# A change to a kernel

A Trainium2 kernel in raw Bass. Each change is traced through the code before it is run; then its result is given, and at the end why.

## The inputs

From the reference program:

~~~python
D_MODEL = 1024
BATCH = 1
SEQ = 512
DEPTH = 1
CHUNK = 64
Q_BLOCK = 128
HEAD_DIM = 64
N_HEADS_SPARSE = 8
N_HEADS_SB = 8
W_SPARSE = N_HEADS_SPARSE * HEAD_DIM
W_SB = N_HEADS_SB * HEAD_DIM
N_IDX_HEADS = 8
IDX_DIM = 64
INDEX_TOPK = 256
N_BUCKETS = 32
MAX_DISTANCE = 128
D_FF = -(-8 * D_MODEL // (3 * 256)) * 256
RMS_EPS = 1e-6
IN_SIZES = (W_SPARSE, W_SPARSE, W_SPARSE,
            N_IDX_HEADS * IDX_DIM, IDX_DIM, N_IDX_HEADS,
            W_SB, W_SB, W_SB,
            D_MODEL, D_MODEL)
IN_WIDTH = sum(IN_SIZES)
kernel_name = 'hybrid_dsa_stickbreaking_block'
_drawn_inputs = setup_inputs
def setup_inputs(seed: int = 0) -> dict:
    key = jax.random.key(seed)
    ks = jax.random.split(key, 16)
    f32 = jnp.float32
    def w(k, shape, fan_in):
        return jax.random.normal(k, shape, f32) * fan_in ** -0.5
    def gain(k):
        return 1.0 + 0.05 * jax.random.normal(k, (DEPTH, D_MODEL), f32)
    return {
        'x': jax.random.normal(ks[0], (BATCH, SEQ, D_MODEL), f32),
        'w_in': w(ks[1], (DEPTH, D_MODEL, IN_WIDTH), D_MODEL),
        'w_branch_sparse': w(ks[2], (DEPTH, W_SPARSE, D_MODEL), W_SPARSE),
        'w_branch_sb': w(ks[3], (DEPTH, W_SB, D_MODEL), W_SB),
        'w_out': w(ks[4], (DEPTH, D_MODEL, D_MODEL), D_MODEL),
        'w_gate_up': w(ks[5], (DEPTH, D_MODEL, 2 * D_FF), D_MODEL),
        'w_down': w(ks[6], (DEPTH, D_FF, D_MODEL), D_FF),
        'g_pre_mix': gain(ks[7]),
        'g_post_mix': gain(ks[8]),
        'g_pre_ffn': gain(ks[9]),
        'g_post_ffn': gain(ks[10]),
        'rel_bias': 0.5 * jax.random.normal(ks[11], (N_BUCKETS, N_HEADS_SPARSE), f32),
    }
def setup_inputs(seed=0):
    import zlib
    import numpy as np
    out = dict(_drawn_inputs(seed))
    spreads = {}
    factors = {}
    for name, (base, spread) in spreads.items():
        noise = np.random.default_rng([zlib.crc32(name.encode()), seed]).standard_normal(out[name].shape)
        drawn = base * np.exp(spread * noise) if base else spread * noise
        out[name] = __import__('jax').numpy.asarray(drawn.astype(out[name].dtype))
    for name, factor in factors.items():
        out[name] = (out[name] * factor).astype(out[name].dtype)
    return out
~~~

## The kernel

This version passes the check below. Parts that the changes do not touch are left out, as marked.

~~~python
import math
from contextlib import ExitStack
import numpy as np
import concourse.bass as bass
from concourse import mybir
F32 = mybir.dt.float32
F32R = mybir.dt.float32r
ACT = mybir.ActivationFunctionType
ALU = mybir.AluOpType
P = 128
D, S = 1024, 512
KC = D // P
TB = S // P
HD = 64
HEADS = 8
PAIRS = HEADS // 2
# ... lines 17 to 20 left out
EPS = 1e-6
BUCKETS, MAX_DISTANCE = 32, 128
W = HEADS * HD
COL_QA, COL_KA, COL_VA, COL_QI = 0, W, 2 * W, 3 * W
COL_KI = 4 * W
COL_QB = COL_KI + HD + HEADS
COL_KB, COL_VB = COL_QB + W, COL_QB + 2 * W
# ... lines 28 to 35 stand in the diff
T_GA = T_QKA + 2 * PAIRS
T_GB = T_GA + KC
T_BR = T_GB + KC
T_OUT = T_BR + KC
T_UP = T_OUT + KC
T_DOWN = T_UP + 2 * FC
T_END = T_DOWN + FC
PACK = {4: 0, 3: 512, 1: 896, 2: 1024}
TRI = 1280
ALL = 2 * HEADS
FILL = T_BR - T_FILL
GATES = T_GA - T_FILL
READ = PAIRS + 2
LAST = 4
REPLACED = -3.4e38
OUTSIDE = -3.0e38
MASKED = -1.0e30
FIRST_FILL = 16
STEPS = (5, 8, 1)
ROUNDS = TOPK // 8
FIRST_ROUNDS = 11
def fill_range(i, part):
    first = FIRST_FILL + i * sum(STEPS) + sum(STEPS[:part])
# ... lines 59 to 61 left out
def t5_bucket(rel):
    half = BUCKETS // 2
# ... lines 64 to 69 left out
def bias_runs():
    runs = []
    for e in range(383):
        b = t5_bucket(e - 255)
        if runs and runs[-1][0] == b:
            runs[-1][2] = e + 1
        else:
# ... lines 77 to 83 stand in the diff
        return ctx.enter_context(nc.semaphore(name))
    top = [0]
    def sb(name, cols, dt=F32, rows=P):
        shape = [rows] + (list(cols) if isinstance(cols, (list, tuple)) else [cols])
        t = nc.alloc_sbuf_tensor_at(name, shape, dt, offset=base + top[0])
        top[0] += -(-int(np.prod(shape[1:])) * 4 // 32) * 32
        return t
    base = -(-nc.sbuf_base // 512) * 512
    h_hi, h_lo = sb("h_hi", [KC, S], F32R), sb("h_lo", [KC, S], F32R)
    raw = sb("raw", [4, 1024])
    w_hi, w_lo = sb("w_hi", [2, 1024], F32R), sb("w_lo", [2, 1024], F32R)
    ident = sb("ident", P)
    big_ident = sb("big_ident", P, F32R)
    neg_tri = sb("neg_tri", [2, P], F32R)
    rel_in_rows = sb("rel_in_rows", HEADS, rows=BUCKETS)
    sumsq, var, std, rstd = (sb(n, 4 * TB) for n in ("sumsq", "var", "std", "rstd"))
    max8 = sb("max8", [3, 8])
    w_tok = sb("w_tok", [TB, HEADS])
    row_max, neg_max, p_sum, p_inv = (sb(n, [2, TB]) for n in ("row_max", "neg_max", "p_sum", "p_inv"))
    rel_t = sb("rel_t", BUCKETS, rows=HEADS)
    rel_far = sb("rel_far", 1, rows=HEADS)
    top[0] = zone1 = -(-top[0] // 512) * 512
# ... lines 106 to 110 left out
    zone2 = top[0]
    e_buf = sb("e_buf", [2, TRI])
    a_hi, a_lo = sb("a_hi", TRI, F32R), sb("a_lo", TRI, F32R)
    q_twice, k_both = sb("q_twice", [2, S], F32R), sb("k_both", [2, S], F32R)
    q_lo = sb("q_lo", [2, S], F32R)
    v_both = sb("v_both", [2, TB, P], F32R)
    att_rest, att_out = sb("att_rest", S, rows=HD), sb("att_out", S)
    bias_mask = sb("bias_mask", TRI)
    toeplitz = sb("toeplitz", [2, 2 * P])
# ... lines 120 to 139 stand in the diff
    ends = sb("ends", TRI)
    top[0] = zone1
    wo_hi, wo_lo = sb("wo_hi", [LAST, D], F32R), sb("wo_lo", [LAST, D], F32R)
    wu_hi, wu_lo = sb("wu_hi", [2, D], F32R), sb("wu_lo", [2, D], F32R)
    top[0] = zone1
    wd_hi, wd_lo = sb("wd_hi", [LAST, D], F32R), sb("wd_lo", [LAST, D], F32R)
    top[0] = zone1
# ... lines 147 to 152 left out
    top[0] = zone2
    m_hi, m_lo = sb("m_hi", [KC, S], F32R), sb("m_lo", [KC, S], F32R)
    x1 = sb("x1", [TB, D])
    end = max(end, top[0])
    ps = ctx.enter_context(nc.psum_tensor("ps", [P, 8, 512], F32))
    flat = ps[:, :, :].rearrange("p b n -> p (b n)")
    def bank(b, cols=512):
        return ps[:, b, 0:cols]
    Z = [2 * 512, 5 * 512]
    def fill_slot(k):
        return (w3_hi, w3_lo, 0) if k % 3 == 2 else (w_hi, w_lo, k % 3)
    def z(s, a, b):
        return flat[:, Z[s] + a:Z[s] + b]
    f_dram = nc.dram_tensor("f_dram", (HEADS, 384), F32, kind="Internal").ap()
# ... lines 167 to 174 stand in the diff
    acc_free = sem("acc_free")
    squared, var_done, root_done, inverse_done = (
        sems(*(f"{n}{k}" for k in range(4))) for n in ("squared", "var_done", "root_done", "inverse_done"))
    x_normed, block_turned, h_hi_done, h_lo_done = sems("x_normed", "block_turned", "h_hi_done", "h_lo_done")
# ... lines 179 to 186 stand in the diff
    v_done, va_kept, vb_kept = sems("v_done", "va_kept", "vb_kept")
    qk_hi_done, q_lo_done, k_lo_done = sems("qk_hi_done", "q_lo_done", "k_lo_done")
    v_hi_done, v_lo_done, scores_done = sems("v_hi_done", "v_lo_done", "scores_done")
    out_done, o_hi_done, o_lo_done = sems("out_done", "o_hi_done", "o_lo_done")
    att_rest_done, att_out_done = sems("att_rest_done", "att_out_done")
    ends_done, keep_done, beta_done, scan_done = sems("ends_done", "keep_done", "beta_done", "scan_done")
    a_hi_done, a_lo_done = sems("a_hi_done", "a_lo_done")
    bias_mask_done, logits_done, neg_max_done, exp_done = sems("bias_mask_done", "logits_done", "neg_max_done", "exp_done")
    p_inv_done, probs_done, probs_turned = sems("p_inv_done", "probs_done", "probs_turned")
    sigmoid_done, gated, mixed, summed = sems("sigmoid_done", "gated", "mixed", "summed")
    m_hi_done, m_lo_done = sems("m_hi_done", "m_lo_done")
    silu_done, act_done, d_hi_done, d_lo_done = sems("silu_done", "act_done", "d_hi_done", "d_lo_done")
    out_rows = out[0].rearrange("(t p) d -> p t d", p=P)
    x_rows = x[0].rearrange("(t p) d -> p t d", p=P)
    win = w_in[0].rearrange("(c p) n -> p c n", p=P)
    wup = w_gate_up[0].rearrange("(c p) n -> p c n", p=P)
    wbr = [w_branch_sparse[0].rearrange("(c p) n -> p c n", p=P),
           w_branch_sb[0].rearrange("(c p) n -> p c n", p=P)]
    block = ctx.enter_context(nc.Block())
    def at(i, n=1):
# ... lines 207 to 216 stand in the diff
            if not isinstance(d, int) or d >= 1:
                sp.wait_ge(raw_in, d * 32)
            if first:
                first(d, j)
            for u in range(2):
                dst, s = src(raw[:, at((d % 2) * 2 + u), :], j, u)
                sp.dma_start(dst, s).then_inc(raw_in, 16)
        def cols(w, first, step_j, step_u):
            def src(dst, j, u):
                return dst.rearrange("p o (c n) -> p (o c) n", c=KC), w[:, :, at(first + j * step_j + u * step_u, P)]
            return src
# ... lines 228 to 241 stand in the diff
            d2 = dst.rearrange("p o (s n) -> p (o s) n", s=2)
            rows = w_in[0][at((2 * j + u) * P, P), :]
            return d2, rows[:, COL_VA:COL_VA + 2 * (COL_VB - COL_VA)].rearrange(
                "p (s n) -> p s n", s=2)[:, :, 0:W]
        loop(T_V, KC // 2, v_rows)
        sp.wait_ge(f_out, 1)
        sp.dma_start(f_dram, f_bias[:, :]).then_inc(f_out, 16)
        pair(T_FILL // 2, 1, heads_b)
        sp.wait_ge(f_out, 17)
        sp.dma_start(f_copies, f_dram.unsqueeze(1).to_broadcast([HEADS, P, 384])).then_inc(f_out, 16)
        def toeplitz_rows(j):
            if j >= 2:
                sp.wait_ge(bias_mask_done, j - 1)
# ... lines 255 to 258 left out
        sp.wait_ge(f_out, 33)
# ... lines 260 to 282 left out
        def rows(w):
# ... lines 284 to 300 left out
        for t in range(TB - 1):
            sp.wait_ge(y_done[t // 2], t % 2 + 1)
            sp.dma_start(out_rows[:, t, :], x1[:, t, :]).then_inc(stored, 16)
        for n in range(2):
            sp.wait_ge(y_done[n], 3 - n)
            half = slice(n * 512, (n + 1) * 512)
            sp.dma_start(out_rows[:, TB - 1, half], x1[:, TB - 1, half]).then_inc(stored, 16)
        sp.wait_ge(stored, 16 * (TB + 1))
    @block.tensor
    def _(pe):
        mm = nc.tensor.matmul
        def weights(t):
            pe.wait_ge(w_hi_done, t + 1)
            pe.wait_ge(w_lo_done, t + 1)
        def chunk_mms(acc, slot, c, first, last, a_hi_, a_lo_, hi=w_hi, lo=w_lo):
# ... lines 316 to 320 left out
        def proj_part(acc, slot, c0, c1, hi=w_hi, lo=w_lo):
            for c in range(c0, c1):
                ins = chunk_mms(acc, slot, c, c == 0, c == KC - 1, h_hi[:, c, :], h_lo[:, c, :], hi, lo)
            return ins
        def proj_blocks(i, t0, t1):
            hi, lo = (w_hi, w_lo) if i < 2 else (wu_hi, wu_lo)
            for c in range(KC):
# ... lines 328 to 338 stand in the diff
                    ins = mm(bank(2 * t + n), a[:, t * P:(t + 1) * P], w[:, slot, n * 512:(n + 1) * 512],
                             start=first and p == 0, stop=last and p == 2)
            return ins
        def token_tile(slot, act_hi_, act_lo_, first, last, order=range(TB), before=None, signal=None):
            for i, t in enumerate(order):
# ... lines 344 to 349 left out
        def block_by_block(end, hi, lo, acts, ready, before=None, lead=LAST):
            steps = [(t, i) for part in ((0, lead), (lead, LAST)) for t in range(2) for i in range(*part)]
            for t, i in steps + [(t, i) for t in range(2, TB) for i in range(LAST)]:
# ... lines 353 to 355 left out
                if before:
                    before(t, i)
                ins = token_block(t, i, *acts[i], False, i == LAST - 1, hi, lo)
                if t == TB - 1:
                    ins.then_inc(tile_done, 1)
# ... lines 361 to 367 stand in the diff
            ins.then_inc(block_turned, 1)
# ... lines 369 to 432 stand in the diff
        pe.wait_ge(idx_relu, HEADS)
        for c in range(KC):
            weights(T_V + c)
            ins = token_tile(c % 2, h_hi[:, c, :], h_lo[:, c, :], c == 0, c == KC - 1,
                             order=(1, 2, 3, 0) if c == 0 else range(TB), before=v_banks if c == 0 else None,
                             signal=v_done if c == KC - 1 else None)
            ins.then_inc(tile_done, 1)
        def fill(first, end):
            for s in range(first, end):
                k, c = s // KC, s % KC
                if c == 0:
# ... lines 444 to 446 left out
                    else:
                        pe.wait_ge(acc_free, READ + k - 1)
                hi, lo, slot = fill_slot(k)
                ins = proj_part(bank(k % 2), slot, c, c + 1, hi, lo)
                if c == KC - 1:
                    ins.then_inc(tile_done, 1)
# ... lines 453 to 559 left out
        def down(c, u, first, order=range(TB), before=None):
# ... lines 561 to 576 left out
    def _(sc):
        run = nc.scalar.activation
        def split(d, u):
            sc.wait_ge(raw_in, d * 32 + 32)
            if not isinstance(d, int) or d >= 1:
                sc.wait_ge(tile_done, d * 2 + (u - 1))
            run(w_hi[:, at(u), :], raw[:, at((d % 2) * 2 + u), :], ACT.Copy).then_inc(w_hi_done, 1)
# ... lines 584 to 586 left out
        def split_qk(i):
            g, h = i // 2, i % 2
            r = slice(HD * h, HD * h + HD)
            sc.wait_ge(acc_free, 2 * g + (PAIRS + 2))
            if i >= 2:
                sc.wait_ge(scores_done, i - 1)
            run(q_twice[r, h, :], proj[r, 2 * g, :], ACT.Copy).then_inc(qk_hi_done, 1)
            run(k_both[r, h, :], proj[r, 2 * g + 1, :], ACT.Copy).then_inc(qk_hi_done, 1)
            o = slice(HD - HD * h, P - HD * h)
            run(q_twice[o, h, :], proj[r, 2 * g, :], ACT.Copy).then_inc(qk_hi_done, 1)
        def split_v(g):
# ... lines 598 to 601 left out
            first = (g * P + W) % (2 * W)
            run(v_both[:, :, :, 0:HD], v_tok[:, :, first:first + P].rearrange("p t (h d) -> p h t d", h=2),
                ACT.Copy).then_inc(v_hi_done, 1)
        def square(k, t, src, dst):
            run(dst, src, ACT.Square, accum_out=sumsq[:, k * TB + t:k * TB + t + 1]).then_inc(squared[k], 1)
        def root(k, t):
            i = slice(k * TB + t, k * TB + t + 1)
            sc.wait_ge(var_done[k], t + 1)
            run(std[:, i], var[:, i], ACT.Sqrt).then_inc(root_done[k], 1)
# ... lines 611 to 652 stand in the diff
        for h in range(HEADS):
            s = h % 2
            sc.wait_ge(idx_scores, h + 1)
            if h >= 2:
# ... lines 657 to 663 stand in the diff
        for c in range(KC - 1):
            split((T_V + c + 2) // 2, c % 2)
        for t in range(TB):
            if t == TB - 1:
                split(T_FILL // 2, 1)
            sc.wait_ge(*((v_done, t + 1) if t < TB - 1 else (tile_done, T_V + KC)))
            run(v_tok[:, t, 0:W], bank(2 * t), ACT.Copy).then_inc(va_kept, 1)
            run(v_tok[:, t, W:2 * W], bank(2 * t + 1), ACT.Copy).then_inc(vb_kept, 1)
        split_v(0)
        nc.scalar.preload_act_table(ACT.Sigmoid)
        def split_fill(k):
            hi, _, slot = fill_slot(k)
            sc.wait_ge(raw_in, (T_FILL + k) // 2 * 32 + 32)
            sc.wait_ge(tile_done, T_FILL + k - 2)
            run(hi[:, slot, :], raw[:, (T_FILL + k) % 4, :], ACT.Copy).then_inc(w_hi_done, 1)
        def tile_end(k):
            sc.wait_ge(tile_done, T_FILL + k + 1)
            slot = k + 2 if k < GATES else k - GATES
# ... lines 682 to 687 left out
            run(proj[:, slot, :], bank(k % 2), ACT.Copy,
                scale=HD ** -0.5 if k < GATES and k % 2 == 0 else 1.0).then_inc(acc_free, 1)
# ... lines 690 to 813 left out
        for u in range(2):
            sc.wait_ge(tile_done, T_UP + u + 1)
            run(w_hi[:, u, :], raw[:, (T_UP + u) % 4, :], ACT.Copy).then_inc(w_hi_done, 1)
            if u == 0:
                run(silu[:, 0, :], bank(0), ACT.Silu).then_inc(silu_done, 1)
        sc.wait_ge(tile_done, T_UP + 3)
        run(silu[:, 1, :], bank(2), ACT.Silu).then_inc(silu_done, 1)
# ... lines 821 to 830 left out
        for i in range(LAST):
            c = FC - LAST + i
            sc.wait_ge(raw_in, (T_DOWN + c) // 2 * 32 + 32)
            run(wd_hi[:, i, :], raw[:, (T_DOWN + c) % 4, :], ACT.Copy).then_inc(w_hi_done, 1)
            run(h_hi[:, i, :], act[:, c, :], ACT.Copy).then_inc(d_hi_done, 1)
        nc.scalar.preload_act_table(ACT.Sqrt)
        for t in range(TB):
            square_sum(3, t, T_END, TB - 1)
            root(3, t)
# ... lines 840 to 855 stand in the diff
        def split_qk(i, tiles):
            g, h = i // 2, i % 2
            r = slice(HD * h, HD * h + HD)
            gp.wait_ge(w_lo_done, tiles)
            gp.wait_ge(q_lo_done, i + 2)
            gp.wait_ge(qk_hi_done, 3 * i + 1)
            nc.gpsimd.tensor_tensor(q_lo[r, h, :], proj[r, 2 * g, :], q_twice[r, h, :], sub).then_inc(q_lo_done, 1)
            gp.wait_ge(q_lo_done, i + 3)
        def split_v(g):
            gp.wait_ge(v_hi_done, g + 1)
            first = (g * P + W) % (2 * W)
            nc.gpsimd.tensor_tensor(v_both[:, :, :, HD:P], v_tok[:, :, first:first + P].rearrange("p t (h d) -> p h t d", h=2),
                                    v_both[:, :, :, 0:HD], sub).then_inc(v_lo_done, 1)
        def rest_out(i):
            r, chunk = slice(HD * (i % 2), HD * (i % 2) + HD), (i // 2 + PAIRS) % KC
            gp.wait_ge(o_hi_done, i + 1)
            nc.gpsimd.tensor_tensor(o_lo[r, chunk, :], att_out[r, :], o_hi[r, chunk, :], sub).then_inc(o_lo_done, 1)
            gp.wait_ge(o_lo_done, i + 1)
        def bias_and_mask(j):
            gp.wait_ge(toep_in[j % 2], j // 2 * 16 + 16)
            if j:
                gp.wait_ge(logits_done, j)
            else:
                gp.wait_ge(mask_done, 1)
            for b in (3, 2, 0, 1):
                a, near = PACK[b + 1], max(b - 1, 0) * P
                end_ = (b + 1) * P
                skip = 2 * P - (end_ - near)
# ... lines 884 to 899 stand in the diff
        ins.then_inc(f_out, 1)
        for u in range(2):
            split(T_V // 2, u)
        gp.wait_ge(qk_hi_done, 1)
        gp.wait_ge(w_lo_done, T_V + 2)
        for h in range(2):
            if h:
                gp.wait_ge(q_lo_done, h)
            nc.gpsimd.memset(q_lo[HD - HD * h:P - HD * h, h, :].bitcast(F32), 0.0).then_inc(q_lo_done, 1)
        gp.wait_ge(q_lo_done, 2)
# ... lines 910 to 914 left out
        def split_fill(k):
            hi, lo, slot = fill_slot(k)
            gp.wait_ge(w_hi_done, T_FILL + k + 1)
            nc.gpsimd.tensor_tensor(lo[:, slot, :], raw[:, (T_FILL + k) % 4, :], hi[:, slot, :], sub).then_inc(w_lo_done, 1)
# ... lines 919 to 927 left out
        for i in range(ALL):
            first, end = fill_range(i, 0)
# ... lines 930 to 962 left out
        gp.wait_ge(d_lo_done, 4 * LAST)
        for i in range(LAST):
            t = T_END - LAST + i
            gp.wait_ge(w_hi_done, t + 1)
            nc.gpsimd.tensor_tensor(wd_lo[:, i, :], raw[:, t % 4, :], wd_hi[:, i, :], sub).then_inc(w_lo_done, 1)
        for t, cols in ((0, D), (1, D), (TB - 1, 512)):
            gp.wait_ge(y_normed, TB + t + 1)
            nc.gpsimd.tensor_tensor(x1[:, t, 0:cols], x1[:, t, 0:cols], y_buf[:, t, 0:cols], ALU.add).then_inc(y_done[0], 1)
    @block.vector
    def _(ve):
        stt, tt, ts = nc.vector.scalar_tensor_tensor, nc.vector.tensor_tensor, nc.vector.tensor_scalar
        sub = ALU.subtract
        def variance(k, t):
            i = slice(k * TB + t, k * TB + t + 1)
            ve.wait_ge(squared[k], t + 1)
            ts(var[:, i], sumsq[:, i], 1.0 / D, EPS, ALU.mult, ALU.add).then_inc(var_done[k], 1)
        def inverse(k, t):
            i = slice(k * TB + t, k * TB + t + 1)
            ve.wait_ge(root_done[k], t + 1)
            nc.vector.reciprocal(rstd[:, i], std[:, i]).then_inc(inverse_done[k], 1)
            ve.wait_ge(inverse_done[k], t + 1)
        def scale_rows(k, t, dst, src, gain):
# ... lines 985 to 1032 stand in the diff
            for b in (3, 2, 1):
                a, n = PACK[b + 1], (b + 1) * P
                src, w = relu_buf[:, h % 2, a:a + n], w_tok[:, b, h:h + 1]
                if h == 0:
                    ins = ts(score[:, a:a + n], src, w, None, ALU.mult)
                else:
# ... lines 1039 to 1042 left out
        def k_rest(i):
# ... lines 1044 to 1046 left out
            tt(k_both[o, h, :], proj[r, 2 * g + 1, :], k_both[r, h, :], sub).then_inc(k_lo_done, 1)
# ... lines 1048 to 1052 left out
        for b in range(TB):
            last = PACK[b + 1] + (b + 1) * P - 1
# ... lines 1055 to 1220 left out
        for i in range(LAST):
            c = FC - LAST + i
            ve.wait_ge(d_hi_done, c + 1)
            tt(h_lo[:, i, :], act[:, c, :], h_hi[:, i, :], sub).then_inc(d_lo_done, 1)
# ... lines 1225 to 1232 left out
        for n in range(2):
            half = slice(n * 512, (n + 1) * 512)
            stt(y_buf[:, t, half], bank(2 * t + n), rstd[:, i:i + 1], g_out_row[:, half], ALU.mult, ALU.mult).then_inc(y_normed, 1)
        ve.wait_ge(y_normed, 2 * TB + 1)
        half = slice(512, D)
        tt(x1[:, t, half], x1[:, t, half], y_buf[:, t, half], ALU.add).then_inc(y_done[1], 1)
    ctx.close()
_INS = ["x", "w_in", "w_branch_sparse", "w_branch_sb", "w_out", "w_gate_up", "w_down",
        "g_pre_mix", "g_post_mix", "g_pre_ffn", "g_post_ffn", "rel_bias"]
def kernel(**inputs):
    import concourse.bacc as bacc
# ... lines 1244 to 1249 stand in the diff
        args.append(nc.dram_tensor(f"in_{name}", a.shape, mybir.dt.from_np(a.dtype), kind="ExternalInput").ap())
    args.append(nc.dram_tensor("out", (1, S, D), F32, kind="ExternalOutput").ap())
    build(nc, *args)
    return run_bass_kernel_spmd(nc, [arrays], core_ids=[0]).results[0]["out"]
~~~

## The check

Each version is built for the chip and then run in the instruction-level simulator with its race detector on. The run must end, and the outputs must be finite and agree with the reference within bounds. A version can fail by a data race, a semaphore race, a deadlock, NaN or inf, wrong values, a read of memory that it has not written, or a refusal by the build. The simulator fills memory that was never written with NaN and refuses most reads of bytes that still belong to an earlier tile. The race detector takes semaphore waits and drains, with what follows from them, as order. Queue order serves between TensorE's matmuls and transposes, except in the row-tile case below; on another engine it does not order a compute instruction's write after an earlier compute instruction's read, whatever the distance. It also counts as data races, when nothing orders them, two engines on one PSUM bank and 32-partition quadrant, reads included; two matmuls from different row tiles of one tiling mode into one bank and quadrant; and two Pool instructions in which different Q7 cores both read or both write the same 16 partitions, the cores being counted from each operand's start partition. A wait on an engine's compute instruction covers its earlier compute instructions. Most reads of SBUF or PSUM bytes last written under another tensor's name are refused, padding included.

## Change 1, to the kernel above

~~~diff
--- before.py
+++ after.py
@@ -28,8 +28,13 @@
 COL_GA = COL_QB + 3 * W
 COL_GB = COL_GA + D
 KW = HD + HEADS
-T_QI = 0
-T_QKB = T_QI + PAIRS
+QI_FIRST = 3
+WQ = QI_FIRST * P + KW
+XW = S + WQ
+FIRST = XW + 4
+WARM = 14
+T_QI3 = 1
+T_QKB = T_QI3 + 1
 T_V = T_QKB + 2
 T_FILL = T_V + KC
 T_QKA = T_FILL + 6
@@ -77,7 +82,7 @@
             runs.append([b, e, e + 1])
     runs[-1][2] = 384
     return runs
-def build(nc, x, w_in, w_branch_sparse, w_branch_sb, w_out, w_gate_up, w_down,
+def build(nc, first, x, w_in, w_branch_sparse, w_branch_sb, w_out, w_gate_up, w_down,
           g_pre_mix, g_post_mix, g_pre_ffn, g_post_ffn, rel_bias, out):
     ctx = ExitStack()
     def sem(name):
@@ -120,20 +125,23 @@
     w3_hi, w3_lo = sb("w3_hi", [1, 1024], F32R), sb("w3_lo", [1, 1024], F32R)
     end = top[0]
     top[0] = zone2
-    x_in = sb("x_in", [TB, D])
+    sq = sb("sq", [2, S])
+    sq_sum = sb("sq_sum", S)
+    sum_hi, sum_lo = sb("sum_hi", S, F32R), sb("sum_lo", S, F32R)
+    rstd_all, ki_f, wi_t = sb("rstd_all", S), sb("ki_f", S), sb("wi_t", S)
     qi_twice, qi_lo = sb("qi_twice", [HEADS, S], F32R), sb("qi_lo", [HEADS, S], F32R)
     ki_both, ki_hi = sb("ki_both", S, F32R), sb("ki_hi", S, F32R)
     end = max(end, top[0])
-    top[0] = zone2
-    wi_t = sb("wi_t", S)
-    top[0] = zone1 + 4 * (16 * S + TB * 1024)
-    kw_raw = sb("kw_raw", [KC, KW])
-    kw_hi, kw_lo = sb("kw_hi", [KC, KW], F32R), sb("kw_lo", [KC, KW], F32R)
-    relu_buf = sb("relu_buf", [2, TRI])
-    x_square = sb("x_square", D)
-    g_in, one_row = sb("g_in", D, rows=1), sb("one_row", P, rows=1)
+    top[0] = zone1
+    xf = sb("xf", [KC, 1024])
+    var_all, std_all, w_scale = sb("var_all", S), sb("std_all", S), sb("w_scale", S)
+    ones = sb("ones", P, F32R)
     tri_f = sb("tri_f", [2, P])
     f_bias, zeros8 = sb("f_bias", 384, rows=HEADS), sb("zeros8", 384, rows=HEADS)
+    top[0] = zone1 + 4 * (16 * S + TB * 1024)
+    wq_hi, wq_lo = sb("wq_hi", [KC, S], F32R), sb("wq_lo", [KC, S], F32R)
+    top[0] = zone1 + 4 * (16 * S + TB * 1024)
+    relu_buf = sb("relu_buf", [2, TRI])
     top[0] = heads_out
     keep_buf = sb("keep_buf", TRI)
     top[0] = heads_out + 4 * KC * S
@@ -167,8 +175,16 @@
     f_copies = nc.dram_tensor("f_copies", (HEADS, P, 384), F32, kind="Internal").ap()
     def sems(*names):
         return [sem(n) for n in names]
-    x_in_got, x1_in = sems(*(f"x_in_got{t}" for t in range(TB))), sems(*(f"x1_in{t}" for t in range(TB)))
-    small_in, first_in, kw_in = sems("small_in", "first_in", "kw_in")
+    x1_in = sems(*(f"x1_in{t}" for t in range(TB)))
+    small_in, first_in = sem("small_in"), sems(*(f"first_in{c}" for c in range(KC)))
+    xg_hi_done, xg_lo_done, wq_hi0_done, wq_hi_done, wq_lo_done = sems(
+        "xg_hi_done", "xg_lo_done", "wq_hi0_done", "wq_hi_done", "wq_lo_done")
+    chunk_done, x_squared, squares_added, sum_hi_done, sum_lo_done = sems(
+        "chunk_done", "x_squared", "squares_added", "sum_hi_done", "sum_lo_done")
+    sum_spread, var_spread, std_spread, rstd_spread = sems("sum_spread", "var_spread", "std_spread", "rstd_spread")
+    x_scaled, x_scaled_gp, xn_hi_done, xn_lo_done = sems("x_scaled", "x_scaled_gp", "xn_hi_done", "xn_lo_done")
+    scale_kept, scale_squared, ki_scaled, wi_kept, qi_lo_done = sems(
+        "scale_kept", "scale_squared", "ki_scaled", "wi_kept", "qi_lo_done")
     g_mix_in, g_ffn_in, g_out_in, wsb_in = sems("g_mix_in", "g_ffn_in", "g_out_in", "wsb_in")
     f_out, stored, toep_in = sem("f_out"), sem("stored"), sems("toep_in0", "toep_in1")
     raw_in, w_hi_done, w_lo_done, tile_done = sems("raw_in", "w_hi_done", "w_lo_done", "tile_done")
@@ -179,8 +195,8 @@
     block_done, y_normed, x1_done = sems("block_done", "y_normed", "x1_done")
     y_done = sems("y_done0", "y_done1")
     const, const_gp, const_ve, tri_in = sems("const", "const_gp", "const_ve", "tri_in")
-    small_turned, far_kept, small_kept, gain_spread = sems("small_turned", "far_kept", "small_kept", "gain_spread")
-    kw_hi_done, kw_lo_done, kw_done, wi_done, w_tok_done = sems("kw_hi_done", "kw_lo_done", "kw_done", "wi_done", "w_tok_done")
+    small_turned, far_kept, small_kept = sems("small_turned", "far_kept", "small_kept")
+    wi_done, w_tok_done = sems("wi_done", "w_tok_done")
     ki_hi_done, ki_halves_done, qi_hi_done, qi_lo_zeroed = sems("ki_hi_done", "ki_halves_done", "qi_hi_done", "qi_lo_zeroed")
     idx_scores, idx_relu, idx_summed = sems("idx_scores", "idx_relu", "idx_summed")
     round_max, round_replaced, mask_done, far_masked = sems("round_max", "round_replaced", "mask_done", "far_masked")
@@ -207,10 +223,9 @@
         return bass.ds(i, n)
     @block.sync
     def _(sp):
+        for c in range(KC):
+            sp.dma_start(xf[:, c, 0:FIRST], first[c, :, :]).then_inc(first_in[c], 16)
         sp.dma_start(rel_in_rows[:, :], rel_bias).then_inc(small_in, 16)
-        sp.dma_start(g_in[:, :], g_pre_mix).then_inc(small_in, 16)
-        for t in range(2):
-            sp.dma_start(x_in[:, t, :], x_rows[:, t, :]).then_inc(x_in_got[t], 16)
         def pair(d, j, src, first=None):
             if not isinstance(d, int) or d >= 2:
                 sp.wait_ge(w_lo_done, (d - 1) * 2)
@@ -228,14 +243,9 @@
         def loop(first_tile, n, src):
             with sp.Fori(0, n) as j:
                 pair(j + first_tile // 2, j, src)
-        first_pair = cols(win, COL_QI, 0, P)
-        sp.dma_start(*first_pair(raw[:, 0:1, :], 0, 0)).then_inc(first_in, 16)
-        for t in range(2, TB):
-            sp.dma_start(x_in[:, t, :], x_rows[:, t, :]).then_inc(x_in_got[t], 16)
         sp.sem_inc(raw_in, 16)
-        sp.dma_start(*first_pair(raw[:, 1:2, :], 0, 1)).then_inc(raw_in, 16)
-        sp.dma_start(kw_raw[:, :, :], win[:, :, COL_KI:COL_KI + KW]).then_inc(kw_in, 16)
-        pair(1, 1, cols(win, COL_QI, 2 * P, P))
+        sp.dma_start(raw[:, 1:2, :].rearrange("p o (c n) -> p (o c) n", c=KC),
+                     win[:, :, COL_QI + QI_FIRST * P:COL_QI + PAIRS * P]).then_inc(raw_in, 16)
         heads_b = cols(win, COL_QB, P, W)
         pair(T_QKB // 2, 0, heads_b)
         def v_rows(dst, j, u):
@@ -328,11 +338,6 @@
                 ins = chunk_mms(bank(i)[:, t0 * P:t1 * P], i % 2, c, c == 0, c == KC - 1,
                                 h_hi[:, c, t0 * P:t1 * P], h_lo[:, c, t0 * P:t1 * P], hi, lo)
             return ins
-        def proj_tile(t, e, slot, acc):
-            weights(t)
-            if not isinstance(e, int) or e >= 2:
-                pe.wait_ge(acc_free, e - 1)
-            proj_part(acc, slot, 0, KC).then_inc(tile_done, 1)
         def token_block(t, slot, act_hi_, act_lo_, first, last, hi=w_hi, lo=w_lo):
             for p, (a, w) in enumerate(((act_hi_, hi), (act_hi_, lo), (act_lo_, hi))):
                 for n in range(2):
@@ -361,7 +366,7 @@
                 elif i == LAST - 1:
                     ins.then_inc(block_done, 1)
         def turn(k, t, src):
-            pe.wait_ge(x_normed, k * TB + t + 1)
+            pe.wait_ge(x_normed, (k - 1) * TB + t + 1)
             for c in range(KC):
                 ins = nc.tensor.transpose(bank(2 * t + c // 4)[:, c % 4 * P:(c % 4 + 1) * P],
                                           src[:, t, c * P:(c + 1) * P], ident[:, :])
@@ -369,64 +374,73 @@
         def first_part(k, tile, u, t0, t1):
             if t0 == 0:
                 weights(tile + u)
-            pe.wait_ge(h_lo_done, k * TB + t1)
+            pe.wait_ge(h_lo_done, (k - 1) * TB + t1)
             ins = proj_blocks(u, t0, t1)
             if t1 == TB:
                 ins.then_inc(tile_done, 1)
+        pe.sem_inc(tile_done, 1)
         pe.wait_ge(const, 2)
-        pe.wait_ge(small_in, 32)
-        mm(ps[0:HEADS, 5, 0:BUCKETS], rel_in_rows[:, :], ident[0:BUCKETS, 0:BUCKETS],
+        for _ in range(WARM):
+            nc.tensor.transpose(bank(6)[:, 0:P], ident[:, :], ident[:, :])
+        first_accs = [(bank(j), j * P, (j + 1) * P) for j in range(QI_FIRST)] + [(ps[0:KW, 4, :], QI_FIRST * P, WQ)]
+        def first_pass(w, act, c, first, last):
+            for acc, a, b in first_accs:
+                ins = mm(acc, w[:, c, a:b], act[:, c, :], start=first, stop=last)
+            return ins
+        for c in range(KC):
+            pe.wait_ge(xg_hi_done, c + 1)
+            pe.wait_ge(*((wq_hi_done, c) if c else (wq_hi0_done, 1)))
+            first_pass(wq_hi, h_hi, c, c == 0, False)
+            if c == KC // 2:
+                pe.wait_ge(sum_lo_done, 1)
+                mm(bank(5), ones[:, :], sum_hi[:, :], start=True, stop=False)
+                mm(bank(5), ones[:, :], sum_lo[:, :], start=False, stop=True).then_inc(sum_spread, 1)
+            pe.wait_ge(xg_lo_done, c + 1)
+            first_pass(wq_hi, h_lo, c, False, False)
+            pe.wait_ge(wq_lo_done, c + 1)
+            first_pass(wq_lo, h_hi, c, False, c == KC - 1).then_inc(chunk_done, 1)
+        pe.wait_ge(small_in, 16)
+        mm(ps[0:HEADS, 6, 0:BUCKETS], rel_in_rows[:, :], ident[0:BUCKETS, 0:BUCKETS],
            start=True, stop=True).then_inc(small_turned, 1)
-        for n in range(2):
-            ins = mm(bank(6 + n), one_row[:, :], g_in[:, n * 512:(n + 1) * 512], start=True, stop=True)
-        ins.then_inc(gain_spread, 1)
-        pe.wait_ge(small_kept, 1)
-        for t in range(3):
-            turn(0, t, x_in)
-        first_part(0, T_QI, 0, 0, 2)
-        turn(0, 3, x_in)
-        first_part(0, T_QI, 1, 0, 2)
-        first_part(0, T_QI, 0, 2, 4)
-        first_part(0, T_QI, 1, 2, 4)
-        pe.wait_ge(kw_hi_done, 1)
-        pe.wait_ge(kw_lo_done, 1)
+        weights(T_QI3)
         for c in range(KC):
-            acc = ps[0:KW, 2, :]
-            mm(acc, kw_hi[:, c, :], h_hi[:, c, :], start=c == 0, stop=False)
-            mm(acc, kw_hi[:, c, :], h_lo[:, c, :], start=False, stop=False)
-            ins = mm(acc, kw_lo[:, c, :], h_hi[:, c, :], start=False, stop=c == KC - 1)
-        ins.then_inc(kw_done, 1)
-        proj_tile(T_QI + 2, 2, 0, bank(0))
-        pe.wait_ge(ki_hi_done, 2)
+            pe.wait_ge(xn_lo_done, c + 1)
+            ins = proj_part(bank(3), T_QI3 % 2, c, c + 1)
+        ins.then_inc(tile_done, 1)
+        pe.wait_ge(wi_kept, 1)
         for t in range(TB):
             ins = mm(ps[:, 7, t * HEADS:(t + 1) * HEADS], wi_t[HD:KW, t * P:(t + 1) * P],
                      ident[HD:KW, HD:KW], start=True, stop=True)
         ins.then_inc(wi_done, 1)
-        proj_tile(T_QI + 3, 3, 1, bank(1))
         def indexer_scores(h):
             j, s = h // 2, h % 2
             if h >= 2:
                 pe.wait_ge(idx_relu, h - 1)
-            if s == 0:
-                pe.wait_ge(acc_free, j + 1)
+            if h == 0:
+                pe.wait_ge(qi_lo_done, PAIRS)
+                pe.wait_ge(ki_halves_done, 3)
+                pe.wait_ge(w_tok_done, 1)
+                pe.wait_ge(small_kept, 1)
             for b in (3, 2, 1):
                 n, rows = (b + 1) * P, slice(b * P, (b + 1) * P)
                 dst = z(s, PACK[b + 1], PACK[b + 1] + n)
                 mm(dst, qi_twice[:, h, rows], ki_both[:, 0:n], start=True, stop=False)
                 ins = mm(dst, qi_lo[:, h, rows], ki_hi[:, 0:n], start=False, stop=True)
             ins.then_inc(idx_scores, 1)
-        pe.wait_ge(ki_halves_done, 3)
-        pe.wait_ge(w_tok_done, 1)
-        for u in range(2):
-            for half in range(2):
-                h = 4 * u + 2 * half
-                indexer_scores(h)
-                indexer_scores(h + 1)
-                if half == 0:
+        def heads_b_steps(first, end):
+            for s in range(first, end):
+                u, c = s // KC, s % KC
+                if c == 0:
                     weights(T_QKB + u)
-                    pe.wait_ge(acc_free, 3 + u)
-                ins = proj_part(bank(u), u, 4 * half, 4 * half + 4)
-            ins.then_inc(tile_done, 1)
+                    pe.wait_ge(qi_lo_done, u + 1)
+                ins = proj_part(bank(u), u, c, c + 1)
+                if c == KC - 1:
+                    ins.then_inc(tile_done, 1)
+        steps = (0, 6, 10, 14, 16)
+        for j in range(PAIRS):
+            heads_b_steps(steps[j], steps[j + 1])
+            indexer_scores(2 * j)
+            indexer_scores(2 * j + 1)
         def v_banks(i):
             if i == TB - 1:
                 pe.wait_ge(acc_free, PAIRS + 2)
@@ -611,42 +625,56 @@
         def block_banks(t):
             return flat[:, 2 * t * 512:(2 * t + 2) * 512].rearrange("p (c n) -> p c n", n=P)
         def round_turned(k, t):
-            sc.wait_ge(block_turned, k * TB + t + 1)
+            sc.wait_ge(block_turned, (k - 1) * TB + t + 1)
             run(h_hi[:, :, t * P:(t + 1) * P], block_banks(t), ACT.Copy).then_inc(h_hi_done, 1)
-        def square_x(t):
-            sc.wait_ge(x_in_got[t], 16)
-            if t:
-                sc.wait_ge(squared[0], t)
-            square(0, t, x_in[:, t, :], x_square[:, :])
+        def round_x(c):
+            sc.wait_ge(first_in[c], 16)
+            run(h_hi[:, c, :], xf[:, c, 0:S], ACT.Copy, scale=xf[:, c, XW:XW + 1]).then_inc(xg_hi_done, 1)
+        def round_wq(c):
+            run(wq_hi[:, c, 0:WQ], xf[:, c, S:XW], ACT.Copy).then_inc(wq_hi_done, 1)
+        def square_x(c):
+            sc.wait_ge(first_in[c], 16)
+            if c >= 2:
+                sc.wait_ge(squares_added, max(1, c - 2))
+            run(sq[:, c % 2, :], xf[:, c, 0:S], ACT.Square).then_inc(x_squared, 1)
+        def round_scaled(c):
+            sc.wait_ge(*((x_scaled_gp, c // 2 + 1) if c % 2 else (x_scaled, c // 2 + 1)))
+            sc.wait_ge(chunk_done, c + 1)
+            run(h_hi[:, c, :], xf[:, c, 0:S], ACT.Copy, scale=xf[:, c, XW:XW + 1]).then_inc(xn_hi_done, 1)
         nc.scalar.preload_act_table(ACT.Sqrt)
-        square_x(0)
-        root(0, 0)
-        square_x(1)
-        sc.wait_ge(first_in, 16)
-        run(w_hi[:, 0, :], raw[:, 0, :], ACT.Copy).then_inc(w_hi_done, 1)
-        root(0, 1)
-        square_x(2)
-        root(0, 2)
-        round_turned(0, 0)
-        square_x(3)
-        round_turned(0, 1)
-        root(0, 3)
-        split(0, 1)
-        round_turned(0, 2)
-        round_turned(0, 3)
-        sc.wait_ge(kw_in, 16)
-        run(kw_hi[:, :, :], kw_raw[:, :, :], ACT.Copy).then_inc(kw_hi_done, 1)
+        sc.sem_inc(w_hi_done, 1)
+        sc.sem_inc(acc_free, PAIRS)
+        round_x(0)
+        for c in range(1, KC // 2 + 1):
+            round_x(c)
+            round_wq(c)
+            square_x(2 * c - 2)
+            square_x(2 * c - 1)
+        sc.wait_ge(squares_added, KC - 1)
+        run(sum_hi[:, :], sq_sum[:, :], ACT.Copy).then_inc(sum_hi_done, 1)
+        for c in range(KC // 2 + 1, KC):
+            round_x(c)
+            round_wq(c)
+        sc.wait_ge(var_spread, 1)
+        run(std_all[:, :], var_all[:, :], ACT.Sqrt).then_inc(std_spread, 1)
+        split(T_QI3 // 2, T_QI3 % 2)
+        for c in range(KC):
+            round_scaled(c)
+            if c == 4:
+                split(T_QKB // 2, 0)
         for t in range(PAIRS):
-            if t == 2:
-                sc.wait_ge(kw_done, 1)
-                run(ki_hi[0:HD, :], ps[0:HD, 2, :], ACT.Copy).then_inc(ki_hi_done, 1)
-                run(wi_t[HD:KW, :], ps[HD:KW, 2, :], ACT.Copy, scale=float(HEADS) ** -0.5).then_inc(ki_hi_done, 1)
-            split((t + 2) // 2, t % 2)
-            sc.wait_ge(tile_done, t + 1)
+            if t == 1:
+                sc.wait_ge(ki_scaled, 1)
+                run(ki_hi[0:HD, :], ki_f[0:HD, :], ACT.Copy).then_inc(ki_hi_done, 1)
+            if t < QI_FIRST:
+                sc.wait_ge(chunk_done, KC)
+            else:
+                split(T_QKB // 2, 1)
+                sc.wait_ge(tile_done, T_QI3 + 1)
             for h in range(2):
                 r, o = slice(HD * h, HD * h + HD), slice(HD - HD * h, P - HD * h)
-                run(qi_twice[r, 2 * t + h, :], ps[r, t % 2, :], ACT.Copy).then_inc(qi_hi_done, 1)
-                run(qi_twice[o, 2 * t + h, :], ps[r, t % 2, :], ACT.Copy).then_inc(qi_hi_done, 1)
+                run(qi_twice[r, 2 * t + h, :], ps[r, t, :], ACT.Copy).then_inc(qi_hi_done, 1)
+                run(qi_twice[o, 2 * t + h, :], ps[r, t, :], ACT.Copy).then_inc(qi_hi_done, 1)
         def keep_sb(j, u, first):
             split(first // 2 + 1, u)
             read_out(first + u, u, j * 2 + u, HD ** -0.5 if u == 0 else 1.0)
@@ -657,7 +685,7 @@
                 sc.wait_ge(idx_summed, h - 1)
             run(relu_buf[:, s, 0:PACK[1]], z(s, 0, PACK[1]), ACT.Relu, scale=HD ** -0.5)
             run(relu_buf[:, s, PACK[2]:TRI], z(s, PACK[2], TRI), ACT.Relu, scale=HD ** -0.5).then_inc(idx_relu, 1)
-            if h % 4 == 3:
+            if h % 4 == 1:
                 keep_sb(0, h // 4, T_QKB)
         split_qk(0)
         split_qk(1)
@@ -840,16 +868,11 @@
     @block.gpsimd
     def _(gp):
         sub = ALU.subtract
-        nc.gpsimd.memset(one_row[:, :], 1.0).then_inc(const, 1)
+        nc.gpsimd.memset(ones[:, :].bitcast(F32), 1.0).then_inc(const, 1)
         nc.gpsimd.memset(ident[:, :], 0.0).then_inc(const_gp, 1)
         gp.wait_ge(const_gp, 1)
         nc.gpsimd.affine_select(ident[:, :], ident[:, :], pattern=[[-1, P]], base=0, channel_multiplier=1,
                                 compare_op=ALU.not_equal, fill=1.0).then_inc(const, 1)
-        nc.gpsimd.memset(zeros8[:, :], 0.0).then_inc(const_gp, 1)
-        nc.gpsimd.memset(tri_f[:, :, :], -1.0).then_inc(const_gp, 1)
-        gp.wait_ge(const_gp, 3)
-        nc.gpsimd.affine_select(tri_f[:, :, :], tri_f[:, :, :], pattern=[[0, 2], [1, P]], base=0, channel_multiplier=-1,
-                                compare_op=ALU.is_ge, fill=0.0).then_inc(tri_in, 1)
         def split(d, u):
             gp.wait_ge(w_hi_done, d * 2 + (u + 1))
             nc.gpsimd.tensor_tensor(w_lo[:, at(u), :], raw[:, at((d % 2) * 2 + u), :], w_hi[:, at(u), :], sub).then_inc(w_lo_done, 1)
@@ -884,16 +907,37 @@
                 ins = nc.gpsimd.tensor_tensor(bias_mask[:, a + near:a + end_], score[:, a + near:a + end_],
                                               toeplitz[:, j % 2, skip:2 * P], ALU.add)
             ins.then_inc(bias_mask_done, 1)
+        def rest_wq(c):
+            gp.wait_ge(*((wq_hi_done, c) if c else (wq_hi0_done, 1)))
+            nc.gpsimd.tensor_tensor(wq_lo[:, c, 0:WQ], xf[:, c, S:XW], wq_hi[:, c, 0:WQ], sub).then_inc(wq_lo_done, 1)
+        def scale_x(c):
+            gp.wait_ge(xg_lo_done, c + 1)
+            nc.gpsimd.tensor_tensor(xf[:, c, 0:S], xf[:, c, 0:S], rstd_all[:, :], ALU.mult).then_inc(x_scaled_gp, 1)
+        gp.sem_inc(w_lo_done, 1)
+        for c in range(KC):
+            rest_wq(c)
+            if c == 3:
+                gp.wait_ge(wq_lo_done, c + 1)
+                for h in range(2):
+                    if h:
+                        gp.wait_ge(qi_lo_zeroed, h)
+                    nc.gpsimd.memset(qi_lo[HD - HD * h:P - HD * h, h::2, :].bitcast(F32), 0.0).then_inc(qi_lo_zeroed, 1)
+                gp.wait_ge(qi_lo_zeroed, 2)
+        gp.wait_ge(rstd_spread, 1)
+        for c in (1, 3, 5):
+            scale_x(c)
+            if c == 3:
+                split(T_QI3 // 2, T_QI3 % 2)
+        scale_x(7)
+        split(T_QKB // 2, 0)
+        gp.wait_ge(w_lo_done, T_QKB + 1)
+        nc.gpsimd.memset(zeros8[:, :], 0.0).then_inc(const_gp, 1)
+        nc.gpsimd.memset(tri_f[:, :, :], -1.0).then_inc(const_gp, 1)
+        gp.wait_ge(const_gp, 3)
+        nc.gpsimd.affine_select(tri_f[:, :, :], tri_f[:, :, :], pattern=[[0, 2], [1, P]], base=0, channel_multiplier=-1,
+                                compare_op=ALU.is_ge, fill=0.0).then_inc(tri_in, 1)
         gp.wait_ge(tri_in, 1)
-        for h in range(2):
-            if h:
-                gp.wait_ge(qi_lo_zeroed, h)
-            nc.gpsimd.memset(qi_lo[HD - HD * h:P - HD * h, h::2, :].bitcast(F32), 0.0).then_inc(qi_lo_zeroed, 1)
-        gp.wait_ge(qi_lo_zeroed, 2)
-        split(0, 0)
-        split(0, 1)
-        for t in range(PAIRS):
-            split((t + 2) // 2, t % 2)
+        split(T_QKB // 2, 1)
         gp.wait_ge(small_kept, 1)
         for b, first, last in bias_runs():
             ins = nc.gpsimd.tensor_scalar(f_bias[:, first:last], zeros8[:, first:last], rel_t[:, b:b + 1], None, ALU.add)
@@ -985,48 +1029,83 @@
             inverse(k, t)
             stt(dst, src, rstd[:, k * TB + t:k * TB + t + 1], gain, ALU.mult, ALU.mult).then_inc(x_normed, 1)
         def rest_turned(k, t):
-            ve.wait_ge(h_hi_done, k * TB + t + 1)
+            ve.wait_ge(h_hi_done, (k - 1) * TB + t + 1)
             tt(h_lo[:, :, t * P:(t + 1) * P], flat[:, 2 * t * 512:(2 * t + 2) * 512].rearrange("p (c n) -> p c n", n=P),
                h_hi[:, :, t * P:(t + 1) * P], sub).then_inc(h_lo_done, 1)
         ve.sem_inc(act_done, 2)
+        def rest_x(c):
+            ve.wait_ge(xg_hi_done, c + 1)
+            stt(h_lo[:, c, :], xf[:, c, 0:S], xf[:, c, XW:XW + 1], h_hi[:, c, :], ALU.mult, sub).then_inc(xg_lo_done, 1)
+        def add_squares(c):
+            ve.wait_ge(x_squared, c + 1)
+            if c == 1:
+                tt(sq_sum[:, :], sq[:, 0, :], sq[:, 1, :], ALU.add).then_inc(squares_added, 1)
+            else:
+                ve.wait_ge(squares_added, c - 1)
+                tt(sq_sum[:, :], sq_sum[:, :], sq[:, c % 2, :], ALU.add).then_inc(squares_added, 1)
+        def scale_x(c):
+            ve.wait_ge(xg_lo_done, c + 1)
+            tt(xf[:, c, 0:S], xf[:, c, 0:S], rstd_all[:, :], ALU.mult).then_inc(x_scaled, 1)
+        def rest_scaled(c):
+            ve.wait_ge(xn_hi_done, c + 1)
+            stt(h_lo[:, c, :], xf[:, c, 0:S], xf[:, c, XW:XW + 1], h_hi[:, c, :], ALU.mult, sub).then_inc(xn_lo_done, 1)
+        ve.wait_ge(first_in[0], 16)
+        nc.vector.tensor_copy(wq_hi[:, 0, 0:WQ], xf[:, 0, S:XW]).then_inc(wq_hi0_done, 1)
+        rest_x(0)
+        for c in range(1, KC // 2 + 1):
+            rest_x(c)
+            if c > 1:
+                add_squares(2 * c - 2)
+            add_squares(2 * c - 1)
+        ve.wait_ge(sum_hi_done, 1)
+        tt(sum_lo[:, :], sq_sum[:, :], sum_hi[:, :], sub).then_inc(sum_lo_done, 1)
+        rest_x(KC // 2 + 1)
+        ve.wait_ge(sum_spread, 1)
+        ts(var_all[:, :], bank(5), 1.0 / D, EPS, ALU.mult, ALU.add).then_inc(var_spread, 1)
+        for c in range(KC // 2 + 2, KC):
+            rest_x(c)
+        ve.wait_ge(std_spread, 1)
+        nc.vector.reciprocal(rstd_all[:, :], std_all[:, :]).then_inc(rstd_spread, 1)
+        ve.wait_ge(rstd_spread, 1)
+        for c in range(0, KC, 2):
+            scale_x(c)
+            if c >= 2:
+                rest_scaled(c - 2)
+                rest_scaled(c - 1)
+        nc.vector.tensor_copy(w_scale[HD:KW, :], rstd_all[HD:KW, :]).then_inc(scale_kept, 1)
+        ve.wait_ge(scale_kept, 1)
+        plain = HD + 2 * QI_FIRST
+        tt(w_scale[HD:plain, :], rstd_all[HD:plain, :], rstd_all[HD:plain, :], ALU.mult).then_inc(scale_squared, 1)
+        rest_scaled(KC - 2)
+        rest_scaled(KC - 1)
+        ve.wait_ge(chunk_done, KC)
+        tt(ki_f[0:HD, :], ps[0:HD, 4, :], rstd_all[0:HD, :], ALU.mult).then_inc(ki_scaled, 1)
+        ve.wait_ge(scale_squared, 1)
+        stt(wi_t[HD:KW, :], ps[HD:KW, 4, :], float(HEADS) ** -0.5, w_scale[HD:KW, :], ALU.mult, ALU.mult).then_inc(wi_kept, 1)
         ve.wait_ge(small_turned, 1)
         far = t5_bucket(-MAX_DISTANCE - 1)
-        nc.vector.tensor_copy(rel_far[:, :], ps[0:HEADS, 5, far:far + 1]).then_inc(far_kept, 1)
+        nc.vector.tensor_copy(rel_far[:, :], ps[0:HEADS, 6, far:far + 1]).then_inc(far_kept, 1)
         ve.wait_ge(far_kept, 1)
-        ts(rel_t[:, :], ps[0:HEADS, 5, 0:BUCKETS], rel_far[:, 0:1], None, sub).then_inc(small_kept, 1)
-        for t in range(TB):
-            variance(0, t)
-            if t == 0:
-                ve.wait_ge(gain_spread, 1)
-            if t == 3:
-                rest_turned(0, 1)
-            scale_rows(0, t, x_in[:, t, :], x_in[:, t, :], flat[:, 6 * 512:8 * 512])
-            if t == 2:
-                rest_turned(0, 0)
-        rest_turned(0, 2)
-        rest_turned(0, 3)
-        ve.wait_ge(kw_hi_done, 1)
-        tt(kw_lo[:, :, :], kw_raw[:, :, :], kw_hi[:, :, :], sub).then_inc(kw_lo_done, 1)
-        ve.wait_ge(tri_in, 1)
-        nc.vector.tensor_copy(neg_tri[:, :, :], tri_f[:, :, :]).then_inc(const_ve, 1)
-        ve.wait_ge(const, 1)
-        ts(big_ident[:, :], ident[:, :], -MASKED, None, ALU.mult).then_inc(const_ve, 1)
+        ts(rel_t[:, :], ps[0:HEADS, 6, 0:BUCKETS], rel_far[:, 0:1], None, sub).then_inc(small_kept, 1)
         for t in range(PAIRS):
-            if t == 2:
-                ve.wait_ge(ki_hi_done, 2)
-                tt(ki_both[HD:P, :], ps[0:HD, 2, :], ki_hi[0:HD, :], sub).then_inc(ki_halves_done, 1)
+            if t == 1:
+                ve.wait_ge(ki_hi_done, 1)
+                tt(ki_both[HD:P, :], ki_f[0:HD, :], ki_hi[0:HD, :], sub).then_inc(ki_halves_done, 1)
                 nc.vector.tensor_copy(ki_both[0:HD, :], ki_hi[0:HD, :]).then_inc(ki_halves_done, 1)
                 nc.vector.tensor_copy(ki_hi[HD:P, :], ki_hi[0:HD, :]).then_inc(ki_halves_done, 1)
             ve.wait_ge(qi_hi_done, 4 * t + 4)
             ve.wait_ge(qi_lo_zeroed, 2)
             for h in range(2):
                 r = slice(HD * h, HD * h + HD)
-                ins = tt(qi_lo[r, 2 * t + h, :], ps[r, t % 2, :], qi_twice[r, 2 * t + h, :], sub)
-            ins.then_inc(acc_free, 1)
-            if t == 2:
-                ve.wait_ge(wi_done, 1)
-                nc.vector.tensor_copy(w_tok[:, :, :].rearrange("p t h -> p (t h)"),
-                                      ps[:, 7, 0:TB * HEADS]).then_inc(w_tok_done, 1)
+                ins = tt(qi_lo[r, 2 * t + h, :], ps[r, t, :], qi_twice[r, 2 * t + h, :], sub)
+            ins.then_inc(qi_lo_done, 1)
+        ve.wait_ge(wi_done, 1)
+        nc.vector.tensor_copy(w_tok[:, :, :].rearrange("p t h -> p (t h)"),
+                              ps[:, 7, 0:TB * HEADS]).then_inc(w_tok_done, 1)
+        ve.wait_ge(tri_in, 1)
+        nc.vector.tensor_copy(neg_tri[:, :, :], tri_f[:, :, :]).then_inc(const_ve, 1)
+        ve.wait_ge(const, 2)
+        ts(big_ident[:, :], ident[:, :], -MASKED, None, ALU.mult).then_inc(const_ve, 1)
         ve.wait_ge(w_tok_done, 1)
         for h in range(HEADS):
             ve.wait_ge(idx_relu, h + 1)
@@ -1244,6 +1323,11 @@
     from concourse.bass_utils import run_bass_kernel_spmd
     nc = bacc.Bacc("TRN2", target_bir_lowering=False, num_devices=1)
     arrays, args = {}, []
+    w, d = inputs["w_in"][0], KC * P
+    laid = np.concatenate([inputs["x"][0].T, w[:, COL_QI:COL_QI + QI_FIRST * P], w[:, COL_KI:COL_KI + KW],
+                           inputs["g_pre_mix"][0][:, None], np.zeros((d, FIRST - XW - 1), np.float32)], axis=1)
+    arrays["in_first"] = np.ascontiguousarray(laid.reshape(KC, P, FIRST))
+    args.append(nc.dram_tensor("in_first", (KC, P, FIRST), F32, kind="ExternalInput").ap())
     for name in _INS:
         a = np.ascontiguousarray(inputs[name])
         arrays[f"in_{name}"] = a
~~~

### Trace

1. The hunks, in order.
   - Constants: T_QI3=1, T_QKB=2, T_V=4, T_FILL=12, WQ=456, XW=968, FIRST=972.
   - `build` gains `first`.
   - SBUF: zone2 holds `sq`…`wi_t`. zone1 holds `xf`, `var_all`, `std_all`, `w_scale`, `ones`, `tri_f`, `f_bias`, `zeros8`. `wq_hi/lo` and `relu_buf` sit at zone1+12288 floats.
   - Semaphores are replaced.
   - SP: eight chunk DMAs, one QI tile into raw slot 1.
   - PE: warm transposes in bank 6, first pass in banks 0, 1, 2, 4, sum in bank 5, tile 3 in bank 3.
   - ACT: rounding, squares, `keep_sb` at h=1,5.
   - Pool: `rest_wq`, `scale_x`, late `tri_f`/`zeros8`.
   - DVE: rests, sums, scaling.
   - Host: the packed input.

2. Input layout. Each row holds x.T (512), QI columns (384), KI and WI (72), the gain (1) and padding (3), together 972 = FIRST ≤ 1024. `xf[:, c, XW:XW+1]` is the gain. `first_in[c]` reaches 16 before each first reader on ACT or DVE. Pool's `rest_wq` follows a `wq_hi` signal, so this closes.

3. Squares. `add_squares(c)` raises `squares_added` to c. `square_x(2)` and `(3)` wait for 1, `square_x(4)` for 2, `square_x(7)` for 5. Each is the count of the add that read that slot. DVE's adds 1, 2+3, 4+5, 6+7 need only squares already issued by ACT. `sum_hi` waits 7 and `sum_lo` waits `sum_hi_done`. PE at c=4 waits `sum_lo_done`, and DVE issues it before `rest_x(5)`. No cycle.

4. First pass. c=0 waits `wq_hi0_done`; c=7 waits `wq_hi_done` 7, and c=1..7 give seven. `round_scaled(c)` overwrites `h_hi[c]` after `chunk_done` c+1, which covers PE's reads and, through `xg_lo_done`, DVE's. `scale_x` follows `rstd_spread`, which follows the Sqrt issued after all ACT reads of x. Even chunks count in `x_scaled`, odd ones in `x_scaled_gp`. Chunk 7 waits 4, and there are four.

5. Arithmetic. Heads 0 to 5 use unnormalised queries. Their positive factor rstd moves into the weight, so `w_scale` is rstd squared on partitions 64..69 and rstd on 70, 71 (`plain`=70). Heads 6, 7 come from the normalised tile. `ki_f` carries its own rstd. `wi_t` is written on 64..71, exactly the rows PE reads. Values close.

6. Tile counts. `pe.sem_inc(tile_done, 1)`, then T_QI3 gives 2, QKB 3 and 4, V 5..12. `w_hi_done` and `w_lo_done` each start at 1; `split(0,1)` gives 2. SP's 16 plus one DMA make `raw_in` 32, and pair 1 waits 32 and fills slots 2, 3. `split(1,0)` waits `tile_done` 1, harmless since slot 0 had no user. `split(1,1)` waits 2, after tile 3.

7. Could `keep_sb` at h=1 lock up? It waits `tile_done` 3. PE's second group runs steps 6..9, finishing tile 2 at s=7 before `indexer_scores(2)`. At h=5 it waits 4, reached in steps 14, 15, which need no later relu. `acc_free` starts at 4 and reaches 6 for `v_banks`. No cycle.

8. PSUM. ACT and DVE walk banks 0..3 with `qi_hi_done` between them; DVE alone reads bank 4. PE fills bank 3 meanwhile, then 7. Bank 6 is read after `small_turned` and rewritten only after `small_kept`. Heads_b enters banks 0 and 1 after `qi_lo_done` 1 and 2. The indexer's banks wait for `qi_lo_done` 4, `w_tok_done` and `small_kept`. These close.

9. Operands. Pool touches SBUF only. The DVE pairs of SBUF inputs start in one quadrant: 0 with 0, 64 with 64. A per-partition scale on ACTIVATE is allowed according to the Trainium skill's ScalarE page. Zone2's new tensors total 1024+512+1024+1536=4096 floats, the old `x_in` size.

10. Zone1. `xf` takes floats 0..8191, `var_all` 8192, `std_all` 8704, `w_scale` 9216, `ones` 9728, `tri_f` 9856..10111, `f_bias` 10112..10495, `zeros8` 10496..10879. Later tenants are `proj` (16·512=8192) and `v_tok` (4·1024=4096). Their allocation lines are left out, but `zone1 + 4 * (16 * S + TB * 1024)` is their joint end, so the new constants lie inside them. In the order of that expression `v_tok` is 8192..12287: its t=1 row is 9216..10239, its t=2 row 10240..11263. Both overlap `f_bias` on partitions 0..7. Before the change `f_bias` lay beyond both.

11. Are the old tenants finished? `xf`: the last readers precede `qi_lo_done`, hence the scores and ACT's first `proj` write. `tri_f`: DVE copies it before its score sums, which ACT waits on. `zeros8`: Pool's reads precede its T_V splits, hence `v_done`. These close.

12. `f_bias` has one more reader: `sp.dma_start(f_dram, f_bias[:, :]).then_inc(f_out, 16)`. Its completion is `f_out` 17. SP issues it after the T_V loop, then issues `pair(T_FILL // 2, 1, heads_b)`, and only afterwards executes `sp.wait_ge(f_out, 17)`. Does ACT learn of it? Before `v_tok[:, 1, 0:W]` ACT has run `split(6, 0)`, waiting `raw_in` 224, and waits `v_done` 2. `raw_in` 224 comes from pair 6, issued before SP's wait on 17. `v_done` comes from PE, whose weights come from ACT and Pool; Pool only raised `f_out` to 1. No printed wait carries 17 to ACT.

13. Does the shared SP queue order it? The Trainium skill's DMA page says completion is not FIFO per issuing engine, and a later k = 1 DMA's semaphore says nothing about an earlier k = 16 DMA's other 15 engines. An 8-row transfer and a 128-row one split differently. In time the small DMA probably ends early, since pair 6 also waits `w_lo_done` 10, but that wait is not order on its completion. The write of `v_tok` t=1 therefore likely races with the read of `f_bias`.

14. Weighing. Counts, values and PSUM close. The remaining fault is likely the unordered reuse of `f_bias` by `v_tok`. It rests on `v_tok` following `proj`; in the other order `f_bias` would fall under late `proj` slots. The forecast is a data race between the SP DMA read and ACT's `v_tok` copy.

Verdict before the run: it fails with a data race (chance of passing: 36 in 100).

### Result

The version passed the check. It also gave the right result on a Trainium2 chip.

## Why change 1 passed

A near version failed with a semaphore race:

~~~text
SemaphoreRace: DVE (I-4895) waits for semaphore $105 first_in >= 16, which can be met by SP (I-132) (incremented it to 16) and also by SP (I-139) (incremented it to 128): on hardware the wait may pass after either.
~~~

From that version to this one:

~~~diff
--- before.py
+++ after.py
@@ -177,5 +177,5 @@
         return [sem(n) for n in names]
     x1_in = sems(*(f"x1_in{t}" for t in range(TB)))
-    small_in, first_in = sems("small_in", "first_in")
+    small_in, first_in = sem("small_in"), sems(*(f"first_in{c}" for c in range(KC)))
     xg_hi_done, xg_lo_done, wq_hi0_done, wq_hi_done, wq_lo_done = sems(
         "xg_hi_done", "xg_lo_done", "wq_hi0_done", "wq_hi_done", "wq_lo_done")
@@ -225,5 +225,5 @@
     def _(sp):
         for c in range(KC):
-            sp.dma_start(xf[:, c, 0:FIRST], first[c, :, :]).then_inc(first_in, 16)
+            sp.dma_start(xf[:, c, 0:FIRST], first[c, :, :]).then_inc(first_in[c], 16)
         sp.dma_start(rel_in_rows[:, :], rel_bias).then_inc(small_in, 16)
         def pair(d, j, src, first=None):
@@ -629,10 +629,10 @@
             run(h_hi[:, :, t * P:(t + 1) * P], block_banks(t), ACT.Copy).then_inc(h_hi_done, 1)
         def round_x(c):
-            sc.wait_ge(first_in, 16 * c + 16)
+            sc.wait_ge(first_in[c], 16)
             run(h_hi[:, c, :], xf[:, c, 0:S], ACT.Copy, scale=xf[:, c, XW:XW + 1]).then_inc(xg_hi_done, 1)
         def round_wq(c):
             run(wq_hi[:, c, 0:WQ], xf[:, c, S:XW], ACT.Copy).then_inc(wq_hi_done, 1)
         def square_x(c):
-            sc.wait_ge(first_in, 16 * c + 16)
+            sc.wait_ge(first_in[c], 16)
             if c >= 2:
                 sc.wait_ge(squares_added, max(1, c - 2))
@@ -1050,5 +1050,5 @@
             ve.wait_ge(xn_hi_done, c + 1)
             stt(h_lo[:, c, :], xf[:, c, 0:S], xf[:, c, XW:XW + 1], h_hi[:, c, :], ALU.mult, sub).then_inc(xn_lo_done, 1)
-        ve.wait_ge(first_in, 16)
+        ve.wait_ge(first_in[0], 16)
         nc.vector.tensor_copy(wq_hi[:, 0, 0:WQ], xf[:, 0, S:XW]).then_inc(wq_hi0_done, 1)
         rest_x(0)
~~~

The most fragile new access is the group of first reads of `xf`. SP issues eight chunk loads with no wait between them. Each now has its own counter: `.then_inc(first_in[c], 16)`, met by `sc.wait_ge(first_in[c], 16)` in `round_x` and `square_x`, and by `ve.wait_ge(first_in[0], 16)` before DVE copies `xf[:, 0, S:XW]`. One load alone can raise each counter to 16. DVE's `rest_x(c)` waits for `xg_hi_done`, and Pool's `rest_wq` for a `wq_hi` signal, so both follow that load.

The near version gave all eight loads one `first_in`. Its message names the DVE wait for 16, which SP's I-132 (to 16) and I-139 (to 128) can both meet. In `square_x` the waits of the form `16 * c + 16` shared that flaw for every `c` below 7; the wait for 128 needs all eight loads.

The deciding rule comes from the message and agrees with the Trainium skill's DMA page: a load's engines finish independently, and increments of several loads in flight can fill a shared count before the wanted one has landed. The page asks for one semaphore per in-flight slot.

The reuse of zone1 also passed. Which of `proj` and `v_tok` lies over `f_bias` is in lines left out. The chip run gave the right result as well.

The trace in hindsight. The forecast was wrong. Step 10 placed `v_tok` at floats 8192..12287 "in the order of that expression". But `16 * S + TB * 1024` is only a sum and fixes no order; the allocation lines are left out. Steps 12 to 14 built the race on that placement. Step 14 even named the other order, and rightly put `f_bias` under late `proj` slots there, but did not test whether that order is safe before it forecast the race.

With `v_tok` first, `proj` would start at float 4096, and `f_bias` at 10112 would fall in `proj` slots 11 and 12. By `slot = k + 2`, slot 11 is fill tile 9, loaded by a pair later than `pair(T_FILL // 2, 1, heads_b)`, hence after SP's `sp.wait_ge(f_out, 17)`. That order would be safe. That no printed wait carries `f_out` 17 to ACT was no finding.

Step 2 closed `first_in[c]` in one phrase. It did not say that the index `[c]` is what matters with eight loads in flight.

To carry over. When a change puts several DMA loads in flight at once, check that every increment of a wait's semaphore that the wait does not count is ordered after the wait, or after the increments that it counts. When buffers are overlaid, a summed size does not show which tenant lies where, so a race resting on that order is not established.
